# A change to a kernel

A Trainium2 kernel in raw Bass. Each change is traced through the code before it is run; then its result is given, and at the end why.

## The inputs

From the reference program:

~~~python
D_MODEL = 1024
BATCH = 1
SEQ = 512
DEPTH = 1
CONV_WIDTH = 512
CONV_KERNEL = 31
N_HEADS = 8
HEAD_K = 64
HEAD_V = 64
KEY_DIM = N_HEADS * HEAD_K
VAL_DIM = N_HEADS * HEAD_V
SHORT_CONV = 4
CHUNK = 64
N_GROUPS = 4
EXPERTS_PER_GROUP = 8
N_EXPERTS = N_GROUPS * EXPERTS_PER_GROUP
TOP_K = 2
D_EXPERT = 256
EPS = 1e-6
IN_SPLITS = (2 * CONV_WIDTH, KEY_DIM, KEY_DIM, VAL_DIM, VAL_DIM, N_HEADS, N_HEADS, D_MODEL, D_MODEL)
D_IN = 2 * CONV_WIDTH + 2 * KEY_DIM + 2 * VAL_DIM + 2 * N_HEADS + 2 * D_MODEL
kernel_name = 'hybrid_conformer_gdn_hiermoe'
_drawn_inputs = setup_inputs
def setup_inputs(seed: int = 0) -> dict:
    key = jax.random.key(seed)
    ks = jax.random.split(key, 24)
    L = DEPTH
    def nrm(k, shape, scale):
        return jax.random.normal(k, shape, dtype=jnp.float32) * scale
    def gain(k, shape):
        return 1.0 + 0.01 * jax.random.normal(k, shape, dtype=jnp.float32)
    dt = jnp.exp(jax.random.uniform(ks[12], (L, N_HEADS), minval=np.log(1e-3), maxval=np.log(1e-1)))
    return {
        'x': nrm(ks[0], (BATCH, SEQ, D_MODEL), 1.0),
        'norm_mix_gain': gain(ks[1], (L, D_MODEL)),
        'w_in': nrm(ks[2], (L, D_MODEL, D_IN), D_MODEL ** -0.5),
        'conv_dw_w': nrm(ks[3], (L, CONV_KERNEL, CONV_WIDTH), CONV_KERNEL ** -0.5),
        'conv_dw_b': nrm(ks[4], (L, CONV_WIDTH), 0.01),
        'conv_ln_gain': gain(ks[5], (L, CONV_WIDTH)),
        'conv_ln_bias': nrm(ks[6], (L, CONV_WIDTH), 0.01),
        'w_conv_out': nrm(ks[7], (L, CONV_WIDTH, D_MODEL), CONV_WIDTH ** -0.5),
        'gdn_conv_w': nrm(ks[8], (L, SHORT_CONV, 2 * KEY_DIM + VAL_DIM), SHORT_CONV ** -0.5),
        'gdn_a_log': jnp.log(jax.random.uniform(ks[9], (L, N_HEADS), minval=1.0, maxval=16.0)),
        'gdn_dt_bias': jnp.log(jnp.expm1(dt)),
        'gdn_norm_gain': gain(ks[10], (L, HEAD_V)),
        'w_gdn_out': nrm(ks[11], (L, VAL_DIM, D_MODEL), VAL_DIM ** -0.5),
        'w_out': nrm(ks[13], (L, D_MODEL, D_MODEL), D_MODEL ** -0.5),
        'norm_ffn_gain': gain(ks[14], (L, D_MODEL)),
        'w_router_group': nrm(ks[15], (L, D_MODEL, N_GROUPS), D_MODEL ** -0.5),
        'b_router_group': nrm(ks[16], (L, N_GROUPS), 0.01),
        'w_router_expert': nrm(ks[17], (L, D_MODEL, N_EXPERTS), D_MODEL ** -0.5),
        'b_router_expert': nrm(ks[18], (L, N_EXPERTS), 0.01),
        'w_expert_gate': nrm(ks[19], (L, N_EXPERTS, D_MODEL, D_EXPERT), D_MODEL ** -0.5),
        'w_expert_up': nrm(ks[20], (L, N_EXPERTS, D_MODEL, D_EXPERT), D_MODEL ** -0.5),
        'w_expert_down': nrm(ks[21], (L, N_EXPERTS, D_EXPERT, D_MODEL), D_EXPERT ** -0.5),
        'final_norm_gain': gain(ks[22], (D_MODEL,)),
    }
def setup_inputs(seed=0):
    import zlib
    import numpy as np
    out = dict(_drawn_inputs(seed))
    spreads = {}
    factors = {'norm_mix_gain': 3.958,
     'conv_dw_b': 3.702,
     'conv_ln_gain': 5.928,
     'conv_ln_bias': 6.505,
     'gdn_norm_gain': 3.866,
     'norm_ffn_gain': 3.301,
     'b_router_group': 5.264,
     'b_router_expert': 3.43,
     'final_norm_gain': 5.655}
    for name, (base, spread) in spreads.items():
        noise = np.random.default_rng([zlib.crc32(name.encode()), seed]).standard_normal(out[name].shape)
        drawn = base * np.exp(spread * noise) if base else spread * noise
        out[name] = __import__('jax').numpy.asarray(drawn.astype(out[name].dtype))
    for name, factor in factors.items():
        out[name] = (out[name] * factor).astype(out[name].dtype)
    return out
~~~

## The kernel

This version passes the check below. Parts that the changes do not touch are left out, as marked.

~~~python
from contextlib import ExitStack
import concourse.bass as bass
from concourse import mybir
F32 = mybir.dt.float32
FR = mybir.dt.float32r
I32 = mybir.dt.int32
ACT = mybir.ActivationFunctionType
ALU = mybir.AluOpType
AX = mybir.AxisListType
P = 128
EPS = 1e-6
NEG = -1e30
# ... lines 13 to 19 left out
    def tell(self, ins, name, by=1):
        ins.then_inc(self[name], by)
        self.count[name] = self.count.get(name, 0) + by
        return self.count[name]
def hybrid_layer(nc, a, out, h2_rows, y_rows, h2T_keep, CAP):
    _, T, D = a["x"].shape
    KT = D // P
    NT = T // P
    CW = a["w_conv_out"].shape[1]
    TAPS = a["conv_dw_w"].shape[1]
# ... lines 30 to 32 left out
    DK = VD // H
    NP = H // 2
    ST = a["gdn_conv_w"].shape[1]
    NG = a["w_router_group"].shape[2]
# ... lines 37 to 40 left out
    HALF = 512
    NH2 = D // HALF
    WSLOT = KT * HALF
# ... lines 44 to 59 left out
    NR = NG + NE
# ... lines 61 to 66 left out
    with ExitStack() as ctx:
        S = Signals(nc, ctx)
        tell = S.tell
        def wait(eng, name, n):
            if not isinstance(n, int) or n > 0:
                eng.wait_ge(S[name], n)
# ... lines 73 to 91 left out
        R_HT = take(KT * T)
        R_RING = take(3 * WSLOT)
# ... lines 94 to 102 left out
        R_UP = take(CF * (T + TAPS - 1))
        R_ACC = take(CF * T)
        R_TMP = take(4 * T)
        def parts(name, off, *shape, dt=FR):
# ... lines 107 to 109 left out
            with ExitStack() as below:
                if off > 0:
                    below.enter_context(nc.sbuf_tensor(f"{name}_below", [P, off], F32))
# ... lines 113 to 138 left out
        x1 = at(R_HT, NT, D)
# ... lines 140 to 171 left out
        ident = at(take(P), P)
# ... lines 173 to 187 left out
        g1 = at(take(KT), KT)
# ... lines 189 to 198 left out
        epsb = at(take(1), 1)
# ... lines 200 to 203 left out
        sm = {n: at(take(NT), NT) for n in ("ss1", "r1", "ss2", "r2", "ss3", "r3", "gm", "gs", "gp", "m1", "m2", "w1",
                                            "w2", "tt", "p1", "p2", "s1", "s2", "v1", "v2", "ix", "mx")}
# ... lines 206 to 209 left out
        wd = [at(o + 2 * EPART, JE, D) for o in slot_at]
        assert slot_at[-1] + ESLOT <= R_ZG and EPART == JE * D
        R_Y = R_ZG
        ysb = [at(R_Y + i * D, D) for i in range(2)]
# ... lines 214 to 219 stand in the diff
        wr_wide = [at(R_S2 + 2 * D + k * NR, NL) for k in range(KT)]
        o2 = R_S2 + 2 * D + KT * NR + NL - NR
        assert o2 + D <= R_RING + 3 * WSLOT
        R_HE = (R_UP + 3 * D, R_MASK)
# ... lines 224 to 228 left out
        h2T = at(R_RING + WSLOT, KT, T)
        h2T_all = at(slot_at[5], KT, T)
        h2 = at(R_UP, NT, D)
        rt = R_TMP
        NRT = NT * NE
        def rte(i):
            return at(rt + i * NRT, NT, NE)
        lg = at(rt + 10 * NRT, NT, NR)
# ... lines 237 to 252 left out
        ohg = at(rt + 10 * NRT + NT * NR, NT, NG)
        dg = at(rt + 10 * NRT + NT * NR + NT * NG, NT, NG)
        rbias = at(rt + 10 * NRT + NT * NR + 2 * NT * NG, NR)
        descg = at(rt + 10 * NRT + NT * NR + 2 * NT * NG + NR, NT, NG)
        ovf = at(rt + 10 * NRT + NT * NR + 3 * NT * NG + NR, 2)
        e0 = rt + 10 * NRT + NT * NR + 3 * NT * NG + NR + 2
# ... lines 259 to 264 left out
        KH = KT // 2
# ... lines 266 to 270 left out
        bank = [ctx.enter_context(nc.psum_tensor(f"bank{i}", [P, 512], F32))[:, :] for i in range(8)]
        steps = list(range(NFIX)) + [EXTRA] + list(range(NFIX, NE))
        NSTEP = len(steps)
        step_of = {s: i for i, s in enumerate(steps)}
# ... lines 275 to 304 left out
        def bc(ap, shape):
            return ap.to_broadcast(shape)
# ... lines 307 to 310 left out
        jobs = {}
# ... lines 312 to 354 left out
        def _(pe):
            used = [None] * 8
            order = list(range(8))
            held = []
            def begin(name, freed_by, b=None):
                if b is None:
                    b = next(i for i in order if i not in held)
                order.remove(b)
                order.append(b)
                if used[b] is not None:
                    wait(pe, *used[b])
                used[b] = freed_by
                jobs[name] = [b, None, None]
                return bank[b]
            def end(ins, name, fam):
                n = tell(ins, fam)
                jobs[name][1:] = [fam, n]
# ... lines 372 to 641 left out
            def scan_gate():
                half, m = halves.pop(0)
# ... lines 644 to 650 left out
            for c in range(NT):
                cs = slice(c * P, (c + 1) * P)
                if c > 0:
                    b = begin(("KS", c), ("st_ready", 2 * c - 1))
# ... lines 655 to 657 left out
                    end(ins, ("KS", c), "scan_mm")
                    b = begin(("QS", c), ("st_ready", 2 * c))
                    for p in range(NP):
                        ins = pe.matmul(b[:, p * P:(p + 1) * P], qT[:, p, cs], Sst[:, p, :], start=True, stop=True)
                    end(ins, ("QS", c), "QS_mm")
                scan_gate()
                b = begin(("VN", c), ("vn_ready", c + 1))
# ... lines 665 to 671 left out
                end(ins, ("VN", c), "scan_mm")
                scan_gate()
                wait(pe, "vn_ready", c + 1)
                if c < NT - 1:
                    b = begin(("DS", c), ("S_ready", 2 * c + 2))
# ... lines 677 to 680 left out
                    end(ins, ("DS", c), "scan_mm")
                b = begin(("OV", c), ("ov_read", c + 1))
# ... lines 683 to 686 left out
                end(ins, ("OV", c), "OV_mm")
# ... lines 688 to 694 left out
            for m in range(KT):
                b = begin(("yc", m), ("yc_ready", m + 1))
# ... lines 697 to 700 left out
                end(ins, ("yc", m), "yc_mm")
# ... lines 702 to 706 left out
            for m in range(KT):
                b = begin(("yd", m), ("yc_ready", KT + m + 1))
                wait(pe, "b_lo", KT + m + 1)
                for f in range(NP):
# ... lines 711 to 743 stand in the diff
                    for m in range(KT):
                        if c == 0:
                            wait(pe, "w_lo_v", NPC + 4 * p + m // 2 + 1)
                        if c == 0 and p == 0:
                            wait(pe, "br_lo", CF + m + 1)
# ... lines 749 to 762 stand in the diff
            hot = Mx.rearrange("p c n -> p (c n)")
            pe.matmul(b[:, 0:NT * NE], triu_s, hot, start=True, stop=False)
            for d in range(1, NT):
                ins = pe.matmul(b[:, d * NE:NT * NE], ones, hot[:, 0:(NT - d) * NE], start=False, stop=(d == NT - 1))
            end(ins, "rank", "route_mm")
            b = begin("count", ("keys", 1), 5)
# ... lines 769 to 772 left out
            end(ins, "count", "route_mm")
            b = begin("rows", ("perm_ready", 3), 4)
# ... lines 775 to 780 left out
            end(ins, "rows", "route_mm")
            b = begin("order", ("sorted", 2), 5)
# ... lines 783 to 785 left out
            end(ins, "order", "route_mm")
            b = begin("rows_e", ("perm_ready", 5), 6)
            wait(pe, "perm_ready", 3)
            for q in range(2):
                ins = pe.transpose(b[0:NE, q * CAP:(q + 1) * CAP], rows_r[0:CAP, q, :], ident[0:CAP, 0:CAP])
            end(ins, "rows_e", "route_mm")
            b = begin("sorted", ("sorted", 8), 7)
# ... lines 793 to 802 left out
            end(ins, "sorted", "route_mm")
            for b in range(5):
                wait(pe, *used[b])
            def ex_tr(g):
# ... lines 807 to 809 left out
                for k in range(KT):
                    ins = pe.transpose(bank[k // KH][:, (k % KH) * n:(k % KH + 1) * n],
                                       hs[g % NHS][0:n, :].rearrange("p (q k) -> p k q", k=KT)[:, k, :], ident[0:n, 0:n])
                ins.then_inc(S["ex_tr"], 1)
            def ex_gu(i):
# ... lines 815 to 819 left out
                o = bank[2 + i % 2]
# ... lines 821 to 883 left out
            with pe.If(fv > 0):
# ... lines 885 to 890 left out
                wait(pe, "h2T_ready", 2 * NT - 1 + KT)
                with pe.Fori(0, NE) as e:
# ... lines 893 to 900 left out
                    for c in range(NT):
                        for hf in range(NH2):
                            if c == 0 and hf == 0:
                                pe.wait_ge(S["ov_hid"], e * JE + JE + 1)
                            pe.wait_ge(S["ov_acc"], e * 2 * NT + c * NH2 + hf + 1)
# ... lines 906 to 910 left out
        def ready(eng, name):
            b, fam, n = jobs[name]
            wait(eng, fam, n)
            return bank[b]
        @block.sync
        def _(sp):
# ... lines 917 to 919 left out
            sp.dma_start(g1, a["norm_mix_gain"][0].rearrange("(p k) -> p k", k=KT)).then_inc(S["ld_small"], 16)
# ... lines 921 to 936 left out
            for i, n in enumerate(("conv_dw_b", "conv_ln_gain", "conv_ln_bias")):
# ... lines 938 to 941 left out
            zeros = list(range(NZ))
# ... lines 943 to 965 left out
            wait(sp, *jobs[("VN", NT - 1)][1:])
# ... lines 967 to 972 left out
            for c in range(NT):
                sp.dma_start(x1[:, c, :], xv[c]).then_inc(S[f"ld_x{c}"], 16)
# ... lines 975 to 983 left out
                sp.dma_start(wd[j], wde[e]).then_inc(S[f"ld_d{j}"], 16)
            fixed = {e: HOME.index(e) for e in range(NFIX)}
            expert_dn(fixed[2], 2)
            expert_gu(fixed[3], 3, (0,))
# ... lines 988 to 995 stand in the diff
            expert_dn(fixed[3], 3)
            expert_gu(fixed[5], 5, (1,))
            expert_dn(fixed[5], 5)
            for c in range(NT - 1):
                wait(sp, "h2_ready", c + 1)
                sp.dma_start(h2_rows[c * P:(c + 1) * P, :], h2[:, c, :]).then_inc(S["st_h2"], 16)
            wait(sp, "wo_mm", 2 * NT)
            expert_gu(fixed[5], 5, (0,))
            expert_gu(fixed[2], 2)
            wait(sp, "h2_ready", NT + 1)
            sp.dma_start(h2_rows[(NT - 1) * P:NT * P, :], h2[:, NT - 1, :]).then_inc(S["st_h2"], 16)
            expert_gu(fixed[0], 0)
            expert_gu(fixed[4], 4)
            expert_dn(fixed[4], 4)
            wait(sp, *jobs["logits"][1:])
            expert_dn(fixed[0], 0)
            wait(sp, "ld_h0", 16)
            expert_gu(fixed[1], 1)
            expert_dn(fixed[1], 1)
            wait(sp, "sorted", 1)
            for s in steps[NFIX:]:
                o = 0 if s == EXTRA else col_of[s]
# ... lines 1018 to 1024 left out
            sp.dma_start(gain3, a["final_norm_gain"].partition_broadcast(P)).then_inc(S["ld_part2"], 16)
# ... lines 1026 to 1042 left out
            for c in range(NT):
                wait(sp, "out_ready", c + 1)
                sp.dma_start(ov[c], x1[:, c, :]).then_inc(S["st_out"], 16)
            wait(sp, "st_out", 16 * NT)
        @block.gpsimd
        def _(gp):
# ... lines 1049 to 1060 left out
            sel(ident, ones, [[1, P]], 0, -1, ALU.is_equal).then_inc(S["consts"], 1)
# ... lines 1062 to 1138 left out
            gp.dma_start(rbias[:, 0:NG], a["b_router_group"][0].partition_broadcast(P)).then_inc(S["ld_rbias"], 16)
            gp.dma_start(rbias[:, NG:NR], a["b_router_expert"][0].partition_broadcast(P)).then_inc(S["ld_rbias"], 16)
            gp.memset(at(o2 - (NL - NR), NL - NR), 0.0).then_inc(S["rconst"], 1)
            gp.iota(desc, [[0, NT], [-1, NE]], NE, 0, allow_small_or_imprecise_dtypes=True).then_inc(S["rconst"], 1)
            gp.iota(descg, [[0, NT], [-1, NG]], NG, 0, allow_small_or_imprecise_dtypes=True).then_inc(S["rconst"], 1)
            gp.iota(rank_row, [[1, CAP]], 0, 0, allow_small_or_imprecise_dtypes=True).then_inc(S["rconst"], 1)
            gp.iota(code_c[:, 0, :, :], [[0, 2], [P, NT]], 1, 1, allow_small_or_imprecise_dtypes=True)\
                .then_inc(S["rconst"], 1)
            gp.iota(code_c[:, 1, :, :], [[T, 2], [P, NT]], 1, 1, allow_small_or_imprecise_dtypes=True)\
                .then_inc(S["rconst"], 1)
# ... lines 1149 to 1151 left out
            sel(half_col, half_col, [[0, 1]], -HP, 1, fill=-2.0).then_inc(S["rconst"], 1)
            gp.iota(e_col, [[0, 1]], 0, 1, allow_small_or_imprecise_dtypes=True).then_inc(S["rconst"], 1)
            link(gp.iota(tie_row, [[-1, NE]], NE - 1, 0, allow_small_or_imprecise_dtypes=True))
            gp.iota(tie_row[:, 0:NFIX], [[-1, NFIX]], first, 0, allow_small_or_imprecise_dtypes=True)\
                .then_inc(S["rconst"], 1)
# ... lines 1157 to 1160 left out
            gp.tensor_tensor(tie_col, tie_col, rank, ALU.add).then_inc(S["rconst"], 1)
# ... lines 1162 to 1201 left out
        def _(act):
            def copy(dst, src, fam, **kw):
                return tell(act.activation(dst, src, ACT.Copy, **kw), fam)
            for c in range(NT):
                act.wait_ge(S[f"ld_x{c}"], 16)
                act.activation(at(R_QK + c * D, D), xs[:, c, :], ACT.Square,
                               accum_out=sm["ss1"][:, c:c + 1]).then_inc(S["ss"], 1)
                act.wait_ge(S["ss"], c + 1)
                if c == 0:
                    act.wait_ge(S["eps_ready"], 1)
                act.activation(sm["ss1"][:, c:c + 1], sm["ss1"][:, c:c + 1], ACT.Sqrt, scale=1.0 / D,
                               bias=epsb).then_inc(S["norms"], 1)
# ... lines 1214 to 1216 left out
            def hi_part(s):
                wait(act, *arrived[s // NPC])
                if slot_user(s) is not None:
                    wait(act, *jobs[("w", slot_user(s))])
                act.activation(as_raw(w_hi[pslot(s)], s), raw(s), ACT.Copy).then_inc(S["w_hi"], 1)
            act.wait_ge(S["ld_small"], 96)
            act.activation(ab_hi, wab, ACT.Copy).then_inc(S["h_hi"], 1)
# ... lines 1224 to 1226 left out
            def softplus():
# ... lines 1228 to 1232 left out
                act.activation(sp_a, sp_a, ACT.Exp, scale=-1.0).then_inc(S["sp"], 1)
                act.wait_ge(S["sp"], 3)
                act.activation(sp_a, sp_a, ACT.Ln, bias=1.0).then_inc(S["sp"], 1)
# ... lines 1236 to 1240 left out
            def squares(n):
# ... lines 1242 to 1244 left out
                act.activation(sq[n % 2], (kT, qT)[n // NP][:, n % NP, :], ACT.Square).then_inc(S["sq_ready"], 1)
            def head_norms(n):
                act.wait_ge(S["ss_mm"], NP * n + NP)
                src = bank[jobs["ss"][0]][:, n * SC:(n + 1) * SC]
                dst, scale, bias = ((nk, 1.0, epsb), (nq, float(DK), epsb64))[n]
# ... lines 1250 to 1290 left out
            def gbc(h):
                if h >= GRP:
                    wait(act, "G_mm", h - GRP + 1)
                for c in range(NT):
                    act.activation(gb[h % GRP][:, c, :], tril_s, ACT.Copy, scale=gt[:, c, h:h + 1]).then_inc(S["gb_ready"], 1)
# ... lines 1296 to 1381 left out
            def square(i):
# ... lines 1383 to 1385 left out
                act.activation(lsq[i % 2], acc[:, i, :], ACT.Square).then_inc(S["lsq_ready"], 1)
# ... lines 1387 to 1417 left out
            def branch_hi(i):
# ... lines 1419 to 1421 left out
                act.activation(b_hi[i % 2], branch_raw(i), ACT.Copy).then_inc(S["b_hi"], 1)
            for c in range(NT):
                gate_c(2 * c)
                if c == NT - 1:
                    wait(act, *jobs[("KS", NT - 1)][1:])
# ... lines 1427 to 1431 left out
                act.activation(o_s, o_t, ACT.Square).then_inc(S["osq"], 1)
                act.wait_ge(S["oss"], c + 1)
                act.activation(ors[:, c, :], oss[:, c, :], ACT.Sqrt, scale=1.0 / DK, bias=epsb).then_inc(S["osq"], 1)
                if c < 2:
                    for i in (2 * c, 2 * c + 1):
                        act.wait_ge(S["xc_ready"], CF + i + 1)
                        o = i * (TAPS + 3)
                        act.activation(acc[:, i, :], acc[:, i, :], ACT.Silu, scale=par[:, o + TAPS + 1:o + TAPS + 2],
                                       bias=par[:, o + TAPS + 2:o + TAPS + 3]).then_inc(S["u_ready"], 1)
                        act.wait_ge(S["u_ready"], i + 1)
                        act.activation(u_hi[:, i, :], acc[:, i, :], ACT.Copy).then_inc(S["br_hi"], 1)
                gate_c(2 * c + 1)
            def wo_high(hf, q):
                wait(act, *arrived[cidx[f"wo{hf}"]])
                ks = slice(2 * q, 2 * q + 2)
                act.activation(wo_hi[hf][q // 2][:, 2 * (q % 2):2 * (q % 2) + 2, :],
                               at(place[cidx[f"wo{hf}"]], KT, HALF)[:, ks, :], ACT.Copy).then_inc(S["w_hi"], 1)
            def y_high(m):
                act.wait_ge(S["y_ready"], m + 1)
                act.activation(y_hi[2 * m // KT][:, m % (KT // 2), :], yT[:, m, :], ACT.Copy).then_inc(S["br_hi"], 1)
# ... lines 1452 to 1454 left out
            act.activation(o_hi.rearrange("p f (c n) -> p f c n", c=NT), oT, ACT.Copy).then_inc(S["br_hi"], 1)
# ... lines 1456 to 1472 left out
            y_high(KT - 1)
            wait(act, "yd_mm", KT)
            for q in range(4):
                wo_high(0, q)
# ... lines 1477 to 1498 stand in the diff
            act.activation(sm["tt"], sm["tt"], ACT.Exp).then_inc(S["route_exp"], 1)
            def heT_copy(g):
                wait(act, "ex_tr", g + 1)
                if g in ring_of and ring_of[g] >= 2:
# ... lines 1503 to 1505 left out
                for half in range(2):
                    ins = act.activation(dst[:, half * KH:(half + 1) * KH, :],
                                         bank[half][:, 0:KH * n].rearrange("p (k n) -> p k n", k=KH), ACT.Copy)
                ins.then_inc(S["heT"], 1)
            def ex_silu(i):
                wait(act, "ex_gu", i + 1)
                wait(act, "ex_hid", i)
                o, n = bank[2 + i % 2], rows_of(steps[i])
# ... lines 1514 to 1518 left out
            def hidT_copy(i):
# ... lines 1520 to 1523 left out
                act.activation(dst, bank[4][:, 0:JE * rows_of(s)].rearrange("p (m n) -> p m n", m=JE), ACT.Copy)\
                    .then_inc(S["hidT"], 1)
            def ex_y(i):
                wait(act, f"st_y{i % 2}", 16 * (i // 2))
                n = rows_of(steps[i])
                if steps[i] in BROAD:
                    for hf in range(NH2):
                        wait(act, "ex_d", outs(i - 1) + hf + 1)
                        act.activation(ysb[i % 2][0:n, hf * HALF:(hf + 1) * HALF], bank[6 + hf][0:n, :], ACT.Copy)\
                            .then_inc(S["ex_y"], 1)
                else:
                    wait(act, "ex_d", outs(i))
                    act.activation(ysb[i % 2][:, 0:HALF], bank[6 + i % 2][:], ACT.Copy).then_inc(S["ex_y"], 1)
# ... lines 1537 to 1539 left out
            for i, s in enumerate(steps):
# ... lines 1541 to 1550 left out
            with act.If(fv > 0):
                for k in range(KT):
                    act.wait_ge(S["h2T_again"], k + 1)
                    act.activation(h2T_all[:, k, :], bank[k][:], ACT.Copy).then_inc(S["h2T_ready"], 1)
                with act.Fori(0, NE) as e:
                    for m in range(JE):
                        act.wait_ge(S["ex_gu"], 2 * (e * JE + m) + NSTEP + 1)
                        act.wait_ge(S["ov_hid"], e * JE + m + 1)
                        act.activation(osil, bank[0][:], ACT.Silu).then_inc(S["ex_sil"], 1)
# ... lines 1560 to 1568 stand in the diff
        def _(v):
            n_chain = [0]
            def link(ins):
                n_chain[0] += 1
                ins.then_inc(S["dve_chain"], 1)
                v.wait_ge(S["dve_chain"], n_chain[0])
            TT, TS, STT = v.tensor_tensor, v.tensor_scalar, v.scalar_tensor_tensor
            link(v.memset(epsb, EPS))
            v.memset(epsb64, EPS * DK).then_inc(S["eps_ready"], 1)
            for c in range(NT):
                v.wait_ge(S["norms"], c + 1)
                link(v.reciprocal(sm["r1"][:, c:c + 1], sm["ss1"][:, c:c + 1]))
                TS(xs[:, c, :], xs[:, c, :], sm["r1"][:, c:c + 1], None, ALU.mult).then_inc(S["xs_ready"], 1)
            v.wait_ge(S["ld_small"], 96)
            for k in range(KT):
                src = ready(v, ("hT", k))
                v.wait_ge(S["h_hi"], k + 1)
                tell(STT(out=h_lo[:, k, :], in0=src[:], scalar=g1[:, k:k + 1], in1=h_hi[:, k, :].bitcast(F32),
# ... lines 1587 to 1597 left out
            def dw(n):
                for _ in range(n):
# ... lines 1600 to 1603 left out
                    prev = bank[dw_bank[i % 2]][:]
                    into = prev if t < TAPS - 1 else acc[:, i, :]
                    if t == 0:
                        if i >= 2:
                            v.wait_ge(S["dw_done"], i - 1)
                        ins = TS(into, upad[:, i, 0:T], par[:, o:o + 1], par[:, o + TAPS:o + TAPS + 1], ALU.mult,
                                 ALU.add)
                    else:
                        v.wait_ge(S["dw_step"], n_tap[0] - 1 if t < TAPS - 1 else n_tap[0])
                        ins = STT(out=into, in0=upad[:, i, t:t + T], scalar=par[:, o + t:o + t + 1],
                                  in1=prev, op0=ALU.mult, op1=ALU.add)
# ... lines 1615 to 1656 left out
            TT(gt, sp_b, bc(alog.unsqueeze(1), [P, NT, H]), ALU.mult).then_inc(S["y_sp"], 1)
# ... lines 1658 to 1687 left out
            def decayed(h):
                kk = ready(v, ("KK", h))
# ... lines 1690 to 1781 left out
            for c in range(NT):
# ... lines 1783 to 1797 left out
                if c < NT - 1:
# ... lines 1799 to 1801 left out
                    for r in range(2):
                        rs = slice(DK * r, DK * r + DK)
                        dst = Sst[rs, :, DK * r:DK * r + DK]
                        if c > 0:
                            link(TT(dst, dst, bc(gls[rs, c, :].unsqueeze(2), [DK, NP, DK]), ALU.mult))
                            tell(TT(dst, dst, src[rs, :, DK * r:DK * r + DK], ALU.add), "S_ready")
# ... lines 1808 to 1811 left out
                if c > 0:
                    v.wait_ge(S["st_ready"], 2 * c)
                    tell(TT(o_t, o_t, src[:], ALU.add), "ov_read")
# ... lines 1815 to 1823 left out
                v.tensor_reduce(oss[:, c, :], heads(o_s), AX.X, ALU.add).then_inc(S["oss"], 1)
                if c > 0:
                    gated(c - 1)
            def wo_low(hf, q):
                v.wait_ge(S["w_hi"], LAST_PIECE + 1 + 4 * (1 - hf) + q + 1)
                ks = slice(2 * q, 2 * q + 2)
                half = slice(2 * (q % 2), 2 * (q % 2) + 2)
                TT(wo_lo[hf][q // 2][:, half, :], at(place[cidx[f"wo{hf}"]], KT, HALF)[:, ks, :],
                   wo_hi[hf][q // 2][:, half, :].bitcast(F32), ALU.subtract)\
# ... lines 1833 to 1851 left out
            for m_ in range(KT):
                src = ready(v, ("yd", m_))
                tell(TT(sig[1][:, m_, :], sig[1][:, m_, :], src[:], ALU.mult), "yc_ready")
                v.wait_ge(S["yc_ready"], KT + m_ + 1)
                TT(yT[:, m_, :], yT[:, m_, :], sig[1][:, m_, :], ALU.add).then_inc(S["y_ready"], 1)
                if m_ > 0:
                    y_low(m_ - 1)
# ... lines 1859 to 1865 stand in the diff
                xx = x1[:, c, hf * HALF:(hf + 1) * HALF]
                tell(TT(xx, xx, src[:], ALU.add), "x1_ready")
# ... lines 1868 to 1889 stand in the diff
            def first_max(dst, x, n, dsc, mx):
                link(v.tensor_reduce(sm[mx], x, AX.X, ALU.max))
                link(TT(dst, x, col(mx, n), ALU.is_equal))
                link(TT(dst, dst, dsc, ALU.mult))
                link(v.tensor_reduce(sm["ix"], dst, AX.X, ALU.max))
                link(TT(dst, dst, col("ix", n), ALU.is_equal))
            glog, elog = lg[:, :, 0:NG], lg[:, :, NG:NR]
            first_max(ohg, glog, NG, descg, "gm")
            TT(dg, glog, col("gm", NG), ALU.subtract).then_inc(S["route_dif"], 1)
            link(TS(ohg, ohg, -NEG, NEG, ALU.mult, ALU.add))
            link(TT(le.rearrange("p c (g e) -> p c g e", g=NG), elog.rearrange("p c (g e) -> p c g e", g=NG),
                    bc(ohg.unsqueeze(3), [P, NT, NG, EG]), ALU.add))
            first_max(oh1, le, NE, desc, "m1")
            link(STT(out=rtmp, in0=oh1, scalar=4 * NEG, in1=le, op0=ALU.mult, op1=ALU.add))
            first_max(oh2, rtmp, NE, desc, "m2")
            TT(Mx, oh1, oh2, ALU.add).then_inc(S["M_onehot"], 1)
            for r, oh in enumerate((oh1, oh2)):
                for q in range(2):
                    TT(codes[:, r, :, q, :], oh, bc(code_c[:, q, r, :].unsqueeze(2), [P, NT, NE]), ALU.mult)\
                        .then_inc(S["codes"], 1)
            TT(sm["tt"], sm["m2"], sm["m1"], ALU.subtract).then_inc(S["route_dif"], 1)
            v.wait_ge(S["route_exp"], 1)
            link(v.tensor_reduce(sm["gs"], dg, AX.X, ALU.add))
            v.wait_ge(S["route_exp"], 2)
            link(TS(sm["gp"], sm["tt"], 1.0, None, ALU.add))
            link(TT(sm["gp"], sm["gp"], sm["gs"], ALU.mult))
            link(v.reciprocal(sm["w1"], sm["gp"]))
            link(TT(sm["w2"], sm["w1"], sm["tt"], ALU.mult))
            src = ready(v, "rank")
            tell(v.tensor_copy(pos.rearrange("p a b -> p (a b)"), src[:, 0:NT * NE]), "routed")
            v.wait_ge(S["routed"], 2)
            v.wait_ge(S["M_onehot"], 1)
            v.wait_ge(S["codes"], 4)
            for r, oh in enumerate((oh1, oh2)):
                tmp, pr = (rtmp, rtmp2)[r], f"p{r + 1}"
                link(TT(tmp, oh, pos, ALU.mult))
                link(v.tensor_reduce(sm[pr], tmp, AX.X, ALU.add))
                for c in range(NT):
                    ins = TS(row_of[:, r, c, :], rank_row, sm[pr][:, c:c + 1], None, ALU.is_equal)
# ... lines 1929 to 1933 left out
            link(STT(out=key_row[0:NE, :], in0=src[0:NE, 0:NE], scalar=float(NE), in1=tie_row[0:NE, :], op0=ALU.mult,
                     op1=ALU.add))
            STT(out=key_col[0:NE, :], in0=src[0:NE, NE:NE + 1], scalar=float(NE), in1=tie_col[0:NE, :], op0=ALU.mult,
                op1=ALU.add).then_inc(S["keys"], 1)
            v.wait_ge(S["keys"], 1)
            link(TS(above[0:NE, :], key_row[0:NE, :], key_col[0:NE, :], None, ALU.is_gt))
            link(v.tensor_reduce(rank[0:NE, :], above[0:NE, :], AX.X, ALU.add))
            TS(perm[0:NE, :], rank_row[0:NE, 0:NE], rank[0:NE, :], None, ALU.is_equal).then_inc(S["perm_ready"], 1)
            TS(on_diag[0:NE, :], ident[0:NE, 0:NE], rank[0:NE, :], None, ALU.mult).then_inc(S["perm_ready"], 1)
            def row_index(codes_of, tmp):
                link(TS(tmp, codes_of, 0.0, NO_ROW, ALU.is_equal, ALU.mult))
                link(STT(out=tmp, in0=codes_of, scalar=-1.0, in1=tmp, op0=ALU.add, op1=ALU.add))
# ... lines 1946 to 1960 left out
            v.tensor_copy(both_e[0:NE], bc(o[:, :, 0:NARROW].unsqueeze(2), [NE, 2, 2, NARROW])).then_inc(S["perm_ready"], 1)
# ... lines 1962 to 1986 left out
            TS(wide_row, rank_of, float(NW), rest, ALU.is_lt, ALU.mult).then_inc(S["sorted"], 1)
            for limit, op, by in ((float(NFIX), ALU.is_lt, -rest), (0.0, ALU.is_equal, rest)):
                link(TS(above, rank_of, limit, by, op, ALU.mult))
                v.wait_ge(S["sorted"], 9)
                link(TT(wide_row, wide_row, above, ALU.add))
            for r, oh in enumerate((oh1, oh2)):
                tmp = (rtmp, rtmp2)[r]
                link(TT(tmp, oh, bc(wide_row.unsqueeze(1), [P, NT, NE]), ALU.mult))
                link(v.tensor_reduce(sm["mx"], tmp, AX.X, ALU.add))
                ins = STT(out=sm[f"v{r + 1}"], in0=sm[f"p{r + 1}"], scalar=-float(NARROW), in1=sm["mx"], op0=ALU.add,
# ... lines 1997 to 2000 left out
            for r, (oh, w) in enumerate(((oh1, "w1"), (oh2, "w2"))):
                vr = f"v{r + 1}"
                link(TT(sm["mx"], sm[w], sm[vr], ALU.mult))
                link(TT(sm["ix"], sm[w], sm["mx"], ALU.subtract))
                link(v.tensor_copy(sm[w], sm["mx"]))
                if r == 0:
                    link(TT(cov, oh, col("ix", NE), ALU.mult))
                else:
                    link(TT(rtmp, oh, col("ix", NE), ALU.mult))
                    link(TT(cov, cov, rtmp, ALU.add))
            link(TT(sm["mx"], sm["v1"], sm["v2"], ALU.add))
            link(TS(sm["mx"], sm["mx"], -1.0, 2.0, ALU.mult, ALU.add))
            v.tensor_reduce(ovf[:, 0:1], sm["mx"], AX.X, ALU.add).then_inc(S["route_dif"], 1)
            for i, s in enumerate(steps):
                wait(v, "ex_sil", i + 1)
                wait(v, "ex_ht", i)
                o, n = bank[2 + i % 2], rows_of(s)
# ... lines 2018 to 2026 left out
            with v.If(fv > 0):
# ... lines 2028 to 2033 left out
                with v.Fori(0, NE) as e:
                    for m in range(JE):
                        v.wait_ge(S["ex_gu"], 2 * (e * JE + m) + NSTEP + 2)
                        v.wait_ge(S["ex_sil"], e * JE + m + NSTEP + 1)
                        TT(ohid[:, m, :], osil, bank[1][:], ALU.mult).then_inc(S["ov_hid"], 1)
                    for c in range(NT):
                        for hf in range(NH2):
                            v.wait_ge(S["ex_d"], e * 2 * NT + c * NH2 + hf + outs(NSTEP - 1) + 1)
                            xx = x1[:, c, hf * HALF:(hf + 1) * HALF]
                            ins = STT(out=xx, in0=bank[2][:], scalar=cov[:, c, 0:1], in1=xx, op0=ALU.mult, op1=ALU.add)
                            ins.then_inc(S["ov_acc"], 1)
                    v.tensor_copy(rtmp[:, :, 0:NE - 1], cov[:, :, 1:NE]).then_inc(S["ov_shift"], 1)
                    v.wait_ge(S["ov_shift"], e * 2 + 2)
                    v.tensor_copy(cov[:, :, 0:NE - 1], rtmp[:, :, 0:NE - 1]).then_inc(S["ov_shift"], 1)
# ... lines 2048 to 2054 stand in the diff
                STT(out=x1[:, c, :], in0=x1[:, c, :], scalar=sm["gm"][:, c:c + 1], in1=gain3, op0=ALU.mult,
                    op1=ALU.mult).then_inc(S["out_ready"], 1)
            for c in range(NT):
                v.wait_ge(S[f"ld_x{c}"], 48)
                for r in range(2):
                    ins = STT(out=x1[:, c, :], in0=gath[c][:, r, :], scalar=sm[f"w{r + 1}"][:, c:c + 1], in1=x1[:, c, :],
                              op0=ALU.mult, op1=ALU.add)
# ... lines 2062 to 2068 left out
_INS = ['x', 'norm_mix_gain', 'w_in', 'conv_dw_w', 'conv_dw_b', 'conv_ln_gain', 'conv_ln_bias', 'w_conv_out',
        'gdn_conv_w', 'gdn_a_log', 'gdn_dt_bias', 'gdn_norm_gain', 'w_gdn_out', 'w_out', 'norm_ffn_gain',
        'w_router_group', 'b_router_group', 'w_router_expert', 'b_router_expert', 'w_expert_gate', 'w_expert_up',
# ... lines 2072 to 2091 left out
~~~

## The check

Each version is built for the chip and then run in the instruction-level simulator with its race detector on. The run must end, and the outputs must be finite and agree with the reference within bounds. A version can fail by a data race, a semaphore race, a deadlock, NaN or inf, wrong values, a read of memory that it has not written, or a refusal by the build. The simulator fills memory that was never written with NaN and refuses most reads of bytes that still belong to an earlier tile. The race detector takes semaphore waits and drains, with what follows from them, as order. Queue order serves between TensorE's matmuls and transposes, except in the row-tile case below; on another engine it does not order a compute instruction's write after an earlier compute instruction's read, whatever the distance. It also counts as data races, when nothing orders them, two engines on one PSUM bank and 32-partition quadrant, reads included; two matmuls from different row tiles of one tiling mode into one bank and quadrant; and two Pool instructions in which different Q7 cores both read or both write the same 16 partitions, the cores being counted from each operand's start partition. A wait on an engine's compute instruction covers its earlier compute instructions. Most reads of SBUF or PSUM bytes last written under another tensor's name are refused, padding included.

## Change 1, to the kernel above

~~~diff
--- before.py
+++ after.py
@@ -214,6 +214,7 @@
         R_S2 = R_RING + 2 * WSLOT
         assert R_Y + 2 * D <= R_UP
         gain2 = at(R_S2, D)
+        gcol = g1
         gain3 = at(slot_at[HOME[3]], D)
         wr = at(R_S2 + 2 * D, KT, NR)
         NL = 64
@@ -711,33 +712,31 @@
                     ins = split_product(b[:], (b_hi[m % 2][:, f, :], b_lo[m % 2][:, f, :]),
                                         (o_hi[:, f, :], o_lo[:, :, f, :]), f == 0, f == NP - 1)
                 end(ins, ("yd", m), "yd_mm")
-            def normed(c):
-                return "h2_ready", c + 1 + (c == NT - 1)
             def copied(c, half):
-                if (c, half) == (NT - 2, 0):
-                    return "h2_ready", NT
-                return "h2T_ready", 2 * c + half + (c < NT - 2)
-            def h2_tile(c):
-                for half in range(2):
-                    b = begin(("h2T", c, half), copied(c, half))
-                    wait(pe, *normed(c))
-                    for k in range(4):
-                        ins = pe.transpose(b[:, k * P:(k + 1) * P],
-                                           h2[:, c, :].rearrange("p (q k) -> p k q", k=KT)[:, 4 * half + k, :], ident)
-                    end(ins, ("h2T", c, half), "route_mm")
-            def logits_tile(c):
-                if c == 0:
+                if half == 1:
+                    return "h2T_ready", c + 1
+                return ("h2T_ready", NT + c + 1) if c < NT - 1 else ("h2_ready", NT)
+            def turn(c, half):
+                b = begin(("xT", c, half), copied(c, half))
+                wait(pe, "x1_ready", (1 - half) * NT + c + 1)
+                for k in range(KH):
+                    kk = half * KH + k
+                    ins = pe.transpose(b[:, k * P:(k + 1) * P], x1[:, c, kk * P:(kk + 1) * P], ident)
+                end(ins, ("xT", c, half), "route_mm")
+            def logits_half(c, half):
+                if c == 0 and half == 1:
                     begin("logits", ("routed", 1))
                     held.append(jobs["logits"][0])
-                    wait(pe, "ld_part2", 48)
+                    wait(pe, "wr_ready", 1)
                     wait(pe, "rconst", 1)
                 b = bank[jobs["logits"][0]]
-                for k in range(KT):
-                    if k % KH == 0:
-                        wait(pe, *copied(c, k // KH))
+                wait(pe, *copied(c, half))
+                for k in range(half * KH, half * KH + KH):
                     ins = pe.matmul(b[:, c * NL:(c + 1) * NL], h2T[:, k, c * P:(c + 1) * P], wr_wide[k],
-                                    start=(k == 0), stop=(k == KT - 1))
-                end(ins, "logits", "route_mm")
+                                    start=(k == KH), stop=(k == KH - 1))
+                if half == 0:
+                    end(ins, "logits", "route_mm")
+                    jobs["logits", c] = list(jobs["logits"])
             for p, hf in enumerate((1, 0)):
                 for c in range(NT):
                     b = begin(("wo", c, hf), ("x1_ready", p * NT + c + 1))
@@ -749,14 +748,15 @@
                         i, k = divmod(m, KT // 2)
                         ins = split_product(b[:], [y[i][:, k, c * P:(c + 1) * P] for y in (y_hi, y_lo)],
                                             [w[hf][i][:, k, :] for w in (wo_hi, wo_lo)], m == 0, m == KT - 1)
+                        if m == 2 and (p, c) != (0, 0):
+                            turn((c - 1) % NT, 1 if p == 0 or c == 0 else 0)
+                        if m == 6 and p == 1 and c > 0:
+                            logits_half(c - 1, 1)
+                            logits_half(c - 1, 0)
                     end(ins, ("wo", c, hf), "wo_mm")
-                    if p == 1 and c > 0:
-                        h2_tile(c - 1)
-                    if p == 1 and c > 1:
-                        logits_tile(c - 2)
-            logits_tile(NT - 2)
-            h2_tile(NT - 1)
-            logits_tile(NT - 1)
+            logits_half(NT - 1, 1)
+            turn(NT - 1, 0)
+            logits_half(NT - 1, 0)
             held.clear()
             b = begin("rank", ("routed", 2))
             wait(pe, "M_onehot", 1)
@@ -988,8 +988,9 @@
             wait(sp, "b_lo", KT)
             load(cidx["wo0"])
             sp.dma_start(gain2, a["norm_ffn_gain"][0].partition_broadcast(P)).then_inc(S["ld_part2"], 16)
-            sp.dma_start(wr[:, :, 0:NG], a["w_router_group"][0].rearrange("(p k) n -> p k n", k=KT)).then_inc(S["ld_part2"], 16)
-            sp.dma_start(wr[:, :, NG:NR], a["w_router_expert"][0].rearrange("(p k) n -> p k n", k=KT)).then_inc(S["ld_part2"], 16)
+            sp.dma_start(wr[:, :, 0:NG], a["w_router_group"][0].rearrange("(k p) n -> p k n", p=P)).then_inc(S["ld_part2"], 16)
+            sp.dma_start(wr[:, :, NG:NR], a["w_router_expert"][0].rearrange("(k p) n -> p k n", p=P)).then_inc(S["ld_part2"], 16)
+            sp.dma_start(gcol, a["norm_ffn_gain"][0].rearrange("(k p) -> p k", p=P)).then_inc(S["ld_part2"], 16)
             wait(sp, "yd_mm", KT)
             expert_gu(fixed[3], 3, (1,))
             wait(sp, "wo_mm", NT)
@@ -1477,22 +1478,26 @@
             junk = at(o2, D)
             act.wait_ge(S["yc_mm"], KT)
             act.wait_ge(S["yc_ready"], 2 * KT)
-            def h2T_copy(c):
-                for half in range(1 if c == NT - 2 else 0, 2):
-                    tell(act.activation(h2T[:, 4 * half:4 * half + 4, c * P:(c + 1) * P],
-                                        ready(act, ("h2T", c, half)).rearrange("p (k n) -> p k n", k=4), ACT.Copy),
-                         "h2T_ready")
-            for c in range(NT):
-                act.wait_ge(S["x1_ready"], NT + c + 1)
-                if c > 0:
-                    act.wait_ge(S["ss"], NT + c)
-                act.activation(junk, x1[:, c, :], ACT.Square, accum_out=sm["ss2"][:, c:c + 1]).then_inc(S["ss"], 1)
-                act.wait_ge(S["ss"], NT + c + 1)
-                act.activation(sm["ss2"][:, c:c + 1], sm["ss2"][:, c:c + 1], ACT.Sqrt, scale=1.0 / D,
-                               bias=epsb).then_inc(S["rms"], 1)
-                if c > 0:
-                    h2T_copy(c - 1)
-            h2T_copy(NT - 1)
+            def xT_copy(c, half):
+                tell(act.activation(h2T[:, KH * half:KH * half + KH, c * P:(c + 1) * P],
+                                    ready(act, ("xT", c, half)).rearrange("p (k n) -> p k n", k=KH), ACT.Copy),
+                     "h2T_ready")
+            for p, (hf, part) in enumerate(((1, "s1"), (0, "ss2"))):
+                for c in range(NT):
+                    act.wait_ge(S["x1_ready"], p * NT + c + 1)
+                    if p + c > 0:
+                        act.wait_ge(S["ss"], (p + 1) * NT + c)
+                    act.activation(junk[:, 0:HALF], x1[:, c, hf * HALF:(hf + 1) * HALF], ACT.Square,
+                                   accum_out=sm[part][:, c:c + 1]).then_inc(S["ss"], 1)
+                    if p == 1:
+                        act.wait_ge(S["ss"], 2 * NT + c + 1)
+                        if c == 0:
+                            act.wait_ge(S["x1_ready"], NT + 1)
+                            act.wait_ge(S["half_ss"], 1)
+                        act.activation(sm["ss2"][:, c:c + 1], sm["ss2"][:, c:c + 1], ACT.Sqrt, scale=1.0 / D,
+                                       bias=sm["s2"][:, c:c + 1]).then_inc(S["rms"], 1)
+                    if p + c > 0:
+                        xT_copy((c - 1) % NT, 1 if p == 0 or c == 0 else 0)
             act.wait_ge(S["route_dif"], 1)
             act.activation(dg, dg, ACT.Exp).then_inc(S["route_exp"], 1)
             act.wait_ge(S["route_dif"], 2)
@@ -1560,9 +1565,9 @@
             for c in range(NT):
                 act.wait_ge(S["x2_ready"], c + 1)
                 if c > 0:
-                    act.wait_ge(S["ss"], 2 * NT + c)
+                    act.wait_ge(S["ss"], 3 * NT + c)
                 act.activation(at(R_UP, D), x1[:, c, :], ACT.Square, accum_out=sm["ss3"][:, c:c + 1]).then_inc(S["ss"], 1)
-                act.wait_ge(S["ss"], 2 * NT + c + 1)
+                act.wait_ge(S["ss"], 3 * NT + c + 1)
                 act.activation(sm["r3"][:, c:c + 1], sm["ss3"][:, c:c + 1], ACT.Sqrt, scale=1.0 / D,
                                bias=epsb).then_inc(S["rms"], 1)
         @block.vector
@@ -1859,7 +1864,8 @@
             y_low(KT - 1)
             for q in range(4):
                 wo_low(0, q)
-            v.wait_ge(S["ld_part2"], 48)
+            v.wait_ge(S["ld_part2"], 64)
+            TT(wr, wr, bc(gcol.unsqueeze(2), [P, KT, NR]), ALU.mult).then_inc(S["wr_ready"], 1)
             v.wait_ge(S["yc_mm"], KT)
             def add_half(c, hf):
                 src = ready(v, ("wo", c, hf))
@@ -1868,22 +1874,29 @@
             for c in range(NT):
                 v.wait_ge(S[f"ld_x{c}"], 32)
                 add_half(c, 1)
+            v.wait_ge(S["ss"], 2 * NT)
+            TS(sm["s2"], sm["s1"], 1.0 / D, EPS, ALU.mult, ALU.add).then_inc(S["half_ss"], 1)
+            v.wait_ge(S["ld_rbias"], 32)
+            v.wait_ge(S["rconst"], 10)
+            def logits_of(c):
+                b, fam, n = jobs["logits", c]
+                wait(v, fam, n)
+                return STT(out=lg[:, c, :], in0=bank[b][:, c * NL:c * NL + NR], scalar=sm["r2"][:, c:c + 1], in1=rbias,
+                           op0=ALU.mult, op1=ALU.add)
             for c in range(NT):
+                if c > 0:
+                    logits_of(c - 1)
                 add_half(c, 0)
                 if c == NT - 1:
-                    src = ready(v, ("h2T", NT - 2, 0))
-                    v.tensor_copy(h2T[:, 0:KH, (NT - 2) * P:(NT - 1) * P], src.rearrange("p (k n) -> p k n", k=KH))\
+                    src = ready(v, ("xT", c, 0))
+                    v.tensor_copy(h2T[:, 0:KH, c * P:(c + 1) * P], src.rearrange("p (k n) -> p k n", k=KH))\
                         .then_inc(S["h2_ready"], 1)
                 v.wait_ge(S["rms"], c + 1)
                 link(v.reciprocal(sm["r2"][:, c:c + 1], sm["ss2"][:, c:c + 1]))
                 v.wait_ge(S["x1_ready"], NT + c + 1)
                 STT(out=h2[:, c, :], in0=x1[:, c, :], scalar=sm["r2"][:, c:c + 1], in1=gain2, op0=ALU.mult,
                     op1=ALU.mult).then_inc(S["h2_ready"], 1)
-            v.wait_ge(S["ld_rbias"], 32)
-            v.wait_ge(S["rconst"], 10)
-            src = ready(v, "logits")
-            tell(TT(lg, src[:, 0:NT * NL].rearrange("p (c n) -> p c n", c=NT)[:, :, 0:NR], bc(rbias.unsqueeze(1), [P, NT, NR]),
-                    ALU.add), "routed")
+            tell(logits_of(NT - 1), "routed")
             v.wait_ge(S["routed"], 1)
             def col(s, n):
                 return bc(sm[s].unsqueeze(2), [P, NT, n])
@@ -2048,7 +2061,7 @@
                     v.wait_ge(S["ov_shift"], e * 2 + 3)
                 v.wait_ge(S["ov_acc"], 2 * NT * NE + 1)
             v.engine_nop().then_inc(S["ov_over"], 1)
-            v.wait_ge(S["ld_part2"], 64)
+            v.wait_ge(S["ld_part2"], 80)
             def final(c):
                 v.wait_ge(S["rms"], NT + c + 1)
                 link(v.reciprocal(sm["gm"][:, c:c + 1], sm["r3"][:, c:c + 1]))
~~~

### Trace

1. The hunks, in order.
 - Names: `gcol = g1` reuses the [P, 8] gain buffer.
 - PE: `h2_tile`/`logits_tile` become `turn`/`logits_half`. They transpose raw `x1` halves into banks, and build logits in one held bank as two half groups per c. Both are called inside the `wo` loop at m == 2 and m == 6.
 - SP: router weights load as `(k p)`, and a fourth DMA writes `gcol`, so `ld_part2` reaches 64.
 - ACT: square sums are taken per half (`s1`, `ss2`), Sqrt takes its bias from `s2`, and `xT_copy` feeds `h2T_ready`.
 - ACT final: `ss` thresholds rise by NT.
 - DVE: scales `wr` (`wr_ready`), computes `s2` (`half_ss`), and evacuates logits per c into `lg`.
 - DVE final: `ld_part2` becomes 80.

2. Constants: NT=4, KT=8, KH=4, NR=36, NL=64, HALF=512. Is the algebra the same? Old logits were (x1·r2·gain)@wr. New logits are r2·(x1@(gain·wr)) + bias. `turn` takes columns kk*128..+128 of `x1`, so partition p of block k is feature k*128+p. Both `wr` loads and `gcol` use `(k p)`, the same map. Values agree.

3. Is the `g1` overwrite safe? Printed readers are the `h_lo` STT on DVE and possibly hidden ACT lines feeding `h_hi`. DVE waits for `h_hi`, and SP waits `b_lo` for KT before this DMA. The `b_lo` producer is left out; if its own waits reach back to these readers, SP's wait covers all of these. The printed lines show no later reader of `g1`.

4. `ld_part2`: gain2, two `wr` loads and gcol give 64, which DVE waits for in full. gain3 is issued after `sorted` 1, far behind `wr_ready`, so it cannot fill that count. Gain3 makes 80, and the final wait is 80. The multiply writes `wr`, and PE waits `wr_ready` 1 before reading `wr_wide`. The extra columns of the last `wr_wide` come from the memset under `rconst` 1. This closes.

5. `ss`: the opening norms give 4. In p=0, increments make 5..8, and the wait before c is 4+c. In p=1, the wait before c=0 is 8, and increments make 9..12. The waits after are 2*4+c+1 = 9..12. The final stage waits 12+c, then 13+c. DVE waits 8 before reading `s1`, writes `s2`, and ACT waits `half_ss` 1 before using it as bias. The result is sqrt(ss2/D + s1/D + EPS), which is correct.

6. `h2T_ready`: ACT copies in the order (0,1),(1,1),(2,1),(3,1),(0,0),(1,0),(2,0), giving counts 1..7. `copied(c,1)` is c+1, and `copied(c,0)` is 5+c for c<3. The last is DVE's copy with `h2_ready` 4. `h2_ready` then runs 1,2,3 for h2 rows, 4 for the copy and 5 for the last row. SP waits 1,2,3 and NT+1=5. The overflow wait `2 * NT - 1 + KT` still starts from 7. This closes.

7. Can the loops block? The middle trip `wo(1,0)` at m=2 needs `x1_ready` 5. That is DVE `add_half(0,0)`, behind `ss` 8, `ld_rbias` and `rconst` 10. ACT reaches `ss` 8 after its copies (0,1) and (1,1), whose turns precede `wo(3,1)`'s completion. The rconst stream is partly left out, but its printed end has no wait on this phase. The last trip: `turn(3,0)` needs `x1_ready` 8, and `wo(3,0)` has ended by then. No cycle is visible.

8. `h2T` is now written from p=0 on, earlier than before. Could it overwrite raw `wo` weights? Their placement is left out. If raw weights are there, `wo_low` on DVE precedes `add_half(0,1)` and waits for `w_hi`. `turn(0,1)` waits `x1_ready` 1, so ACT's copy comes after both readers. The placement of the hi/lo splits for hf=1 is not printed, so that point rests unresolved.

9. Transposes inside an open `wo` group: `begin` moves the wo bank to the end of `order`, so `turn` takes another bank. The group in the wo bank is not disturbed. In the logits bank, c's group opens with start at k=4 and closes at k=3. Groups for different c do not interleave. By the Trainium skill's PSUM page, start clears bits over the bank, not data, so the columns of finished c survive.

10. The logits bank is now read by DVE while PE still has work for it. `logits_of(c-1)` reads `bank[b][:, c*NL...]`, and PE later writes columns of the next c in the same bank. The PSUM page says to guard by bank and quadrant, not address, so disjoint columns do not help. Each PE write of c must therefore come after DVE's read of c-1.
 - c=1: `logits_half(1,1)` runs in `wo(2,0)` at m=6. Before it, at m=2, `turn(1,0)` waits `x1_ready` 4+2=6. DVE runs `logits_of(0)` and then `add_half(1,0)`, which makes 6. The wait covers the read. Ordered.
 - c=2: `logits_half(2,1)` is in `wo(3,0)` at m=6. `turn(2,0)` at m=2 waits `x1_ready` 7, which DVE makes after `logits_of(1)`. Ordered.
 - c=3: the code after the loop is `logits_half(NT - 1, 1)`, then `turn(NT - 1, 0)`. The wait on `x1_ready` 8, which would cover `logits_of(2)`, sits in that turn, after the four matmuls.

11. Does something else order c=3? `logits_half(3,1)` waits only `copied(3,1)` = `h2T_ready` 4, made by ACT from `turn(3,1)` in `wo(0,0)`. The last wait on DVE before it is `x1_ready` 7 in `turn(2,0)`. DVE's `logits_of(2)` comes after the instruction making 7 and waits for the logits count raised at m=6 of `wo(3,0)`. PE then issues the m=7 products with no wait (the c==0 waits do not apply), ends `wo(3,0)`, and goes directly to `logits_half(3,1)`. `held` keeps the bank the same, and `begin` is not called for it. So for DVE's read of columns 128..163 and PE's writes to columns 192..255, in all four quadrants of that bank, neither `x1_ready` 7 nor `h2T_ready` 4 gives an order.

12. Remaining places. `lg` slices are disjoint, and `routed` 1 comes from the last `logits_of`, after the earlier ones on DVE. `r2` for c-1 was linked before its use. The STT has a single PSUM input, which is legal. `junk` writes stay behind `yc_mm` and `yc_ready`. DVE's copy of ("xT",3,0) is in its own bank.

13. Weighing: counts, algebra and bank handover close. The likely fault is that of steps 10 and 11, an edge that neither `x1_ready` 7 nor `h2T_ready` 4 gives. The detector counts two engines on one bank and quadrant. The forecast is a data race between DVE's `logits_of(2)` read and PE's `logits_half(3, 1)` matmuls in the logits bank.

Verdict before the run: it fails with a data race (chance of passing: 6 in 100).

### Result

The version was refused by the build.

~~~text
ValueError: Your last dimension for in_norm_ffn_gain_dram ap.ap=[[1, 128], [128, 8]] isn't contiguous! This results in O(n) DMAs for 1 element each. Fix or silence with `dma_start(..., allow_slow_non_contiguous=True)` or `with nc.allow_non_contiguous_dma(reason=...)`, which add [1, 1] padding
  line 2102, in kernel: hybrid_layer(nc, args, out, h2_rows, y_rows, h2T_keep, CAP)
  line 915, in hybrid_layer: @block.sync
  line 993, in _: sp.dma_start(gcol, a["norm_ffn_gain"][0].rearrange("(k p) -> p k", p=P)).then_inc(S["ld_part2"], 16)
~~~

## Why change 1 failed

Another version passed the same check. Against the failing version (the hunks that bear on the fault; 3 others are left out):

~~~diff
--- before.py
+++ after.py
@@ -724,19 +724,19 @@
                     ins = pe.transpose(b[:, k * P:(k + 1) * P], x1[:, c, kk * P:(kk + 1) * P], ident)
                 end(ins, ("xT", c, half), "route_mm")
             def logits_half(c, half):
-                if c == 0 and half == 1:
-                    begin("logits", ("routed", 1))
-                    held.append(jobs["logits"][0])
+                if half == 1:
+                    begin(("logits", c), ("x1_ready", NT + c + 2) if c < NT - 1 else ("routed", 1))
+                    held.append(jobs["logits", c][0])
                     wait(pe, "wr_ready", 1)
                     wait(pe, "rconst", 1)
-                b = bank[jobs["logits"][0]]
+                b = bank[jobs["logits", c][0]]
                 wait(pe, *copied(c, half))
                 for k in range(half * KH, half * KH + KH):
-                    ins = pe.matmul(b[:, c * NL:(c + 1) * NL], h2T[:, k, c * P:(c + 1) * P], wr_wide[k],
+                    ins = pe.matmul(b[:, 0:NL], h2T[:, k, c * P:(c + 1) * P], wr_wide[k],
                                     start=(k == KH), stop=(k == KH - 1))
                 if half == 0:
-                    end(ins, "logits", "route_mm")
-                    jobs["logits", c] = list(jobs["logits"])
+                    end(ins, ("logits", c), "route_mm")
+                    held.clear()
             for p, hf in enumerate((1, 0)):
                 for c in range(NT):
                     b = begin(("wo", c, hf), ("x1_ready", p * NT + c + 1))
@@ -990,7 +989,7 @@
             sp.dma_start(gain2, a["norm_ffn_gain"][0].partition_broadcast(P)).then_inc(S["ld_part2"], 16)
             sp.dma_start(wr[:, :, 0:NG], a["w_router_group"][0].rearrange("(k p) n -> p k n", p=P)).then_inc(S["ld_part2"], 16)
             sp.dma_start(wr[:, :, NG:NR], a["w_router_expert"][0].rearrange("(k p) n -> p k n", p=P)).then_inc(S["ld_part2"], 16)
-            sp.dma_start(gcol, a["norm_ffn_gain"][0].rearrange("(k p) -> p k", p=P)).then_inc(S["ld_part2"], 16)
+            sp.dma_start(gcol, a["norm_ffn_gain"][0].rearrange("(k p) -> p k", p=P), allow_slow_non_contiguous=True).then_inc(S["ld_part2"], 16)
             wait(sp, "yd_mm", KT)
             expert_gu(fixed[3], 3, (1,))
             wait(sp, "wo_mm", NT)
@@ -1879,9 +1878,8 @@
             v.wait_ge(S["ld_rbias"], 32)
             v.wait_ge(S["rconst"], 10)
             def logits_of(c):
-                b, fam, n = jobs["logits", c]
-                wait(v, fam, n)
-                return STT(out=lg[:, c, :], in0=bank[b][:, c * NL:c * NL + NR], scalar=sm["r2"][:, c:c + 1], in1=rbias,
+                src = ready(v, ("logits", c))
+                return STT(out=lg[:, c, :], in0=src[:, 0:NR], scalar=sm["r2"][:, c:c + 1], in1=rbias,
                            op0=ALU.mult, op1=ALU.add)
             for c in range(NT):
                 if c > 0:
~~~

The message names `sp.dma_start(gcol, a["norm_ffn_gain"][0].rearrange("(k p) -> p k", p=P))`. The source holds 1024 contiguous values. Viewed this way its pattern is `[[1, 128], [128, 8]]`: 128 partitions a step of 1 apart, then 8 elements a step of 128 apart. The last dimension is not contiguous, so the copy would be 128 × 8 = 1024 one-element transfers, and `dma_start` raises ValueError while the SP block is traced.

The deciding rule, that the builder refuses this unless told otherwise, comes from the message. The Trainium skill's DMA page states the cost behind it: a strided last dimension lowers to one descriptor per element.

The kernel's older load, `rearrange("(p k) -> p k", k=KT)`, gives each partition 8 adjacent values. The two `wr` loads keep `n` last, so their rows are contiguous.

The repair adds `allow_slow_non_contiguous=True` and leaves the `"(k p) -> p k"` view as it was. It permits the slow pattern and does not remove it. That is sufficient here, since the objection concerns efficiency and the `(k p)` map agrees with the transposes of `x1`.

On a chip. The build refuses this version, so no program exists and nothing reaches a chip.

The trace in hindsight. Steps 2 and 4 looked at this DMA and missed the fault. Step 2 checked only that `gcol` and `wr` share the `(k p)` map, and step 4 only counted `ld_part2`; both assumed that a correct mapping is an acceptable DMA. Writing out strides for `"(k p) -> p k", p=P` gives a last step of 128, against 1 for the printed `g1` load.

The race claimed in steps 10 and 11 was not run. It does not follow from the printed lines: `x1_ready` 7 does not order `logits_of(2)` before the matmuls of `logits_half(NT - 1, 1)` in the shared bank, but PE's wait for `h2T_ready` 7 in `logits_half(2, 0)` does, since ACT makes that copy after its wait for `x1_ready` 8, which DVE raises after `logits_of(2)`. The build in any case ended earlier, so step 13 ranked wrongly. Step 7 also missed a cycle in the printed lines. At m == 6 of `wo(1,0)`, `logits_half(0, 0)` waits for `h2T_ready` 5. ACT makes that copy only after its wait for `x1_ready` 6, which DVE raises only once `wo(1,0)` has ended. Had the build accepted this version, that deadlock would have come before the matmuls of `logits_half(NT - 1, 1)` could be reached. The hunks printed above do not show how the passing version avoids it.

In the passing version the c do not share one logits bank. `begin(("logits", c), ...)` takes a separate bank for each c, to be freed for c < 3 by `x1_ready` NT + c + 2, which DVE raises after `logits_of(c)`. `logits_of` reads that bank through `ready`.

To carry over. When a change adds or re-lays a DMA, write out the step and count of each dimension on the DRAM side and check that the last dimension is contiguous or that the call carries the builder's permission. Do this before tracing semaphores, since a build refusal precedes any race.
